# A change to a kernel

A Trainium2 kernel in Tile. Each change is traced through the code before it is run; then its result is given, and at the end why.

## The inputs

From the reference program:

~~~python
D_MODEL = 1024
BATCH = 1
SEQ = 256
DEPTH = 2
N_MIXERS = 2
N_SSM_LAYERS = (DEPTH + 1) // 2
N_ATTN_LAYERS = DEPTH // 2
SSM_WIDTH = D_MODEL
SSM_GROUP = 16
SSM_GROUPS = SSM_WIDTH // SSM_GROUP
SSM_STATE = 64
DT_MIN = 1e-3
DT_MAX = 1e-1
HEAD_DIM = 128
N_HEADS = D_MODEL // HEAD_DIM
ATTN_WIDTH = N_HEADS * HEAD_DIM
ROT_DIM = HEAD_DIM // 4
ROPE_THETA = 500000.0
MOBA_BLOCK = 256
MOBA_TOPK = 3
Q_CHUNK = 128
NORM_EPS = 1e-6
kernel_name = "hybrid_s5_moba_interleaved"
_drawn_inputs = setup_inputs
def setup_inputs(seed: int = 0) -> dict:
    key = jax.random.key(seed)
    ks = jax.random.split(key, 20)
    f32 = jnp.float32
    na, nb = N_SSM_LAYERS, N_ATTN_LAYERS
    G, P, C = SSM_GROUPS, SSM_STATE, SSM_GROUP
    x = jax.random.normal(ks[0], (BATCH, SEQ, D_MODEL), f32)
    norm_g = 1.0 + 0.02 * jax.random.normal(ks[1], (DEPTH, D_MODEL), f32)
    ssm_w_in = jax.random.normal(ks[2], (na, D_MODEL, 2 * SSM_WIDTH), f32) * D_MODEL ** -0.5
    ssm_a_re = -0.5 + 0.01 * jax.random.normal(ks[3], (na, G, P), f32)
    ssm_a_im = (jnp.pi * jnp.arange(P, dtype=f32))[None, None, :] + 0.01 * jax.random.normal(ks[4], (na, G, P), f32)
    ssm_log_dt = jax.random.uniform(ks[5], (na, G), f32, minval=float(np.log(DT_MIN)), maxval=float(np.log(DT_MAX)))
    ssm_b_re = jax.random.normal(ks[6], (na, G, P, C), f32) * (2 * C) ** -0.5
    ssm_b_im = jax.random.normal(ks[7], (na, G, P, C), f32) * (2 * C) ** -0.5
    ssm_c_re = jax.random.normal(ks[8], (na, G, C, P), f32) * P ** -0.5
    ssm_c_im = jax.random.normal(ks[9], (na, G, C, P), f32) * P ** -0.5
    ssm_d = jax.random.normal(ks[10], (na, SSM_WIDTH), f32)
    ssm_w_glu = jax.random.normal(ks[11], (na, SSM_WIDTH, SSM_WIDTH), f32) * SSM_WIDTH ** -0.5
    ssm_b_glu = 0.01 * jax.random.normal(ks[12], (na, SSM_WIDTH), f32)
    ssm_w_out = jax.random.normal(ks[13], (na, SSM_WIDTH, D_MODEL), f32) * SSM_WIDTH ** -0.5
    attn_w_in = jax.random.normal(ks[14], (nb, D_MODEL, 4 * ATTN_WIDTH), f32) * D_MODEL ** -0.5
    attn_q_gain = 1.0 + 0.02 * jax.random.normal(ks[15], (nb, HEAD_DIM), f32)
    attn_k_gain = 1.0 + 0.02 * jax.random.normal(ks[16], (nb, HEAD_DIM), f32)
    attn_w_out = jax.random.normal(ks[17], (nb, ATTN_WIDTH, D_MODEL), f32) * ATTN_WIDTH ** -0.5
    return {"x": x, "norm_g": norm_g, "ssm_w_in": ssm_w_in, "ssm_a_re": ssm_a_re,
            "ssm_a_im": ssm_a_im, "ssm_log_dt": ssm_log_dt, "ssm_b_re": ssm_b_re,
            "ssm_b_im": ssm_b_im, "ssm_c_re": ssm_c_re, "ssm_c_im": ssm_c_im,
            "ssm_d": ssm_d, "ssm_w_glu": ssm_w_glu, "ssm_b_glu": ssm_b_glu,
            "ssm_w_out": ssm_w_out, "attn_w_in": attn_w_in, "attn_q_gain": attn_q_gain,
            "attn_k_gain": attn_k_gain, "attn_w_out": attn_w_out}
def setup_inputs(seed=0):
    import zlib
    import numpy as np
    out = dict(_drawn_inputs(seed))
    spreads = {}
    factors = {'norm_g': 7.234,
     'ssm_a_re': 8.0,
     'ssm_a_im': 3.15,
     'ssm_log_dt': 3.205,
     'ssm_b_re': 4.369,
     'ssm_b_im': 4.462,
     'ssm_c_re': 4.43,
     'ssm_c_im': 4.402,
     'ssm_b_glu': 8.0,
     'attn_q_gain': 8.0,
     'attn_k_gain': 8.0}
    for name, (base, spread) in spreads.items():
        noise = np.random.default_rng([zlib.crc32(name.encode()), seed]).standard_normal(out[name].shape)
        drawn = base * np.exp(spread * noise) if base else spread * noise
        out[name] = __import__('jax').numpy.asarray(drawn.astype(out[name].dtype))
    for name, factor in factors.items():
        out[name] = (out[name] * factor).astype(out[name].dtype)
    return out
~~~

## The kernel

This version passes the check below. Parts that the changes do not touch are left out, as marked.

~~~python
import math
from contextlib import ExitStack, contextmanager
import numpy as np
import concourse.bass as bass
import concourse.tile as tile
from concourse import mybir
from concourse._compat import with_exitstack
import concourse._compat as _compat
def _warn_once_fixed(msg, *args, **kwargs):
    pass
_compat.warn_once_per_call_stack = _warn_once_fixed
_compat.log.warn_once_per_call_stack = _warn_once_fixed
F = mybir.dt.float32
FR = mybir.dt.float32r
I32 = mybir.dt.int32
AF = mybir.ActivationFunctionType
OP = mybir.AluOpType
ADD, SUB, MUL, MAX, MIN = OP.add, OP.subtract, OP.mult, OP.max, OP.min
D = 1024
S = 256
NG, NC, NP = 64, 16, 64
T = 4
M = S // T
H = 8
HD = 128
ROT = 32
EPS = 1e-6
MAGIC = 12582912.0
TWO_PI = float(np.float32(6.2831845))
C_ID, C_PM, C_MK, C_M, C_K, C_CS, C_SG, C_I16, C_RE, C_RU = 0, 128, 192, 320, 384, 388, 516, 518, 534, 536
C_N = 792
def constants():
    c = np.zeros((128, C_N), np.float32)
    c[:, C_ID:C_ID + 128] = np.eye(128)
    for g in range(NG):
        fq, j = divmod(g, 32)
        jp, j2 = divmod(j, 2)
        c[g, C_PM + jp * 4 + fq * 2 + j2] = 1.0
    q, k = np.arange(128)[:, None], np.arange(128)[None, :]
    c[:, C_MK:C_MK + 128] = np.where(k <= q, 0.0, -1e30)
# ... lines 41 to 59 left out
class Program:
    MARK = {"PE": 0, "DVE": 1, "ACT": 2, "POOL": 3, "SP": 4}
    ISSUE = {"SP": 620, "ACT": 650, "POOL": 1050}
    def __init__(self, sbuf, psum, paper):
        self.sbuf, self.psum, self.paper = sbuf, psum, paper
        self.ops, self.seen = [], {}
        self.turn, self.sizes, self.stand, self.last, self.prev, self.users, self.got = {}, {}, {}, {}, {}, {}, {}
        self.open, self.gone, self.log = None, set(), []
    def tile(self, shape, dt=F, name=None, bufs=1, psum=False):
# ... lines 69 to 74 left out
        t = self.paper.dram_tensor(f"{slot}_as_{k}", (128, size), dt).ap()
# ... lines 76 to 84 left out
    def real(self, x):
        if not hasattr(x, "tensor") or x.tensor.name not in self.stand:
            return x
        name = x.tensor.name
        if name not in self.got:
            slot, dt, size, psum = self.stand[name]
            self.got[name] = (self.psum if psum else self.sbuf).tile([128, size], dt, name=slot)
        t = self.got[name]
        y = bass.AP(tensor=t.tensor, offset=x.offset, ap=[list(d) for d in x.ap])
        return y if y.dtype == x.dtype else y.bitcast(x.dtype)
    def engine(self, handle, name):
        prog = self
        class Handle:
            def __getattr__(self, method):
                return lambda *a, **k: prog.add(handle, name, method, a, k)
        return Handle()
    @staticmethod
    def region(x):
        row = int(np.prod(x.tensor.shape[1:]))
        p, f = divmod(int(x.offset), row)
        idx = np.zeros(1, np.int64) + f
        for step, n in list(x.ap)[1:]:
            if step:
                idx = (idx[:, None] + step * np.arange(n)[None, :]).ravel()
        bits = np.zeros(row, np.uint8)
        bits[idx] = 1
        return x.tensor.name, p, p + x.ap[0][1], int.from_bytes(np.packbits(bits).tobytes(), "big")
    def add(self, handle, eng, method, a, k):
        aps = [x for x in a if hasattr(x, "tensor")] + [v for q, v in k.items() if hasattr(v, "tensor") and q not in ("out", "accum_out")]
        outs = [k[q] for q in ("out", "accum_out") if q in k]
        if "out" not in k:
            outs.append(aps.pop(0))
        onchip = lambda x: x.tensor.name in self.stand
        n = lambda x: int(np.prod(x.shape[1:]))
        out = outs[-1]
        psum = any(onchip(x) and self.stand[x.tensor.name][3] for x in aps + outs)
# ... lines 121 to 158 left out
        if eng == "PE":
            rows, m = aps[0].shape[0], n(aps[0])
            cycles = 2 * rows if method == "transpose" else n(aps[1]) * (1 if aps[0].dtype == FR else 4)
            first = int(aps[0].offset) // int(np.prod(aps[0].tensor.shape[1:]))
            op.parts.append((first, rows, max(1, 128 // m), cycles * rows / 128))
            op.columns = sum(w / min(side, sum(q[:2] == (f, r) for q in op.parts)) for f, r, side, w in op.parts)
        if eng == "ACT" and not dma:
            f = a[2] if len(a) > 2 else AF.Copy
            op.table = {AF.Silu: 0, AF.Sin: 0, AF.Gelu_apprx_tanh: 1, AF.Exp: 2}.get(f)
        if dma:
            run = out.ap[-1][1] if len(aps[0].ap) > 1 else 1
            run = min(aps[0].ap[-1][1], out.ap[-1][1]) if aps[0].ap[-1][0] == 1 else 1
            op.nbytes = int(np.prod(out.shape)) * 4 * (1 if run * 4 >= 512 else 2)
        for x, w in [(x, False) for x in aps] + [(x, True) for x in outs]:
            if not onchip(x):
                continue
# ... lines 175 to 196 left out
    def fixed(self):
        self.chain = {}
        yield
        self.chain = None
    @contextmanager
    def group(self):
        self.grouping, self.open = True, None
        yield
        self.grouping, self.open = False, None
    def lag(self, a, b, kind):
        if kind < 0:
            return None
        if a.nbytes:
            return 1000
        if a.eng == b.eng:
            return SAME[a.eng] if kind else 0
        return LAG.get((a.eng, b.eng), 70)
    def lay(self, after, way, forth):
        ops = self.ops
        left, ready = [0] * len(ops), [0.0] * len(ops)
        for row in after:
            for j, _ in row:
                left[j] += 1
        free = {e: 549.0 if e == "SP" else 550.0 for e in self.MARK}
        wait = {e: [o.i for o in ops if o.eng == e and not left[o.i]] for e in self.MARK}
        dma = hwdge = swdge = 0.0
        start, stop = [0.0] * len(ops), [0.0] * len(ops)
        table, columns = None, {}
        for _ in ops:
            t, e = min((max(free[e], min(ready[i] for i in w)), e) for e, w in wait.items() if w)
            able = [i for i in wait[e] if ready[i] <= t]
            i = max(able, key=lambda i: (way[i] - (4000 if ops[i].table not in (None, table) else 0), -i))
            o = ops[i]
            wait[e].remove(i)
# ... lines 231 to 234 left out
            if e == "PE" and forth:
                left_over, at = cost, t
                while left_over > 0:
                    tick = int(at // TICK)
                    pace = 1 if columns.get(tick - 1, 0) >= BUSY else 2
                    part = min(left_over, ((tick + 1) * TICK - at) / pace + 1e-6)
                    columns[tick] = columns.get(tick, 0) + o.columns * part / cost
                    left_over -= part
                    at += part * pace
                cost = at - t
            if o.nbytes and e != "POOL":
# ... lines 246 to 262 left out
    def order(self):
# ... lines 264 to 275 left out
        for _ in range(ROUNDS):
            start, stop = self.lay(succ, way, True)
            if best is None or max(stop) < best[0]:
                best = (max(stop), way)
            self.log.append((max(stop), 0))
            way = self.lay(pred, stop, False)[1]
        way = self.nudged(best[1], NUDGES)
        self.start, stop = self.lay(succ, way, True)
        self.log.append((max(stop), 0))
        return sorted(ops, key=lambda o: (self.start[o.i], o.i))
    def nudged(self, way, seeds):
        way, n = np.array(way), len(self.ops)
        engine = np.array([self.MARK[o.eng] for o in self.ops])
# ... lines 289 to 298 left out
    def emit(self):
        for o in self.order():
            for handle, method, a, k in o.calls:
                getattr(handle, method)(*map(self.real, a), **{q: self.real(v) for q, v in k.items()})
TICK, BUSY = 10240 / 3, 3600
SAME = {"PE": 0, "DVE": 127, "ACT": 140, "POOL": 95, "SP": 0}
LAG = {("ACT", "PE"): 250, ("ACT", "POOL"): 170, ("DVE", "ACT"): 128, ("DVE", "PE"): 230, ("DVE", "POOL"): 155,
       ("PE", "ACT"): 196, ("PE", "DVE"): 196}
ROUNDS = 6
NUDGES = (
)
WARM = 14
POOL_LO = range(8, 18)
ROT_B = (0, 1, 2, 3)
ROT_A, ROT_I, ROT_G = (1, 2, 3), (1, 2, 3), (1, 2, 3)
LATE = 3
NX, NP_, NZ, NT, NS = 3, 2, 3, 2, 3
TURNS = 3
N2 = 2
EV = ()
EV_G = ()
YZ_G = True
YL_G = ()
ADD_G = ()
PB_G = ()
HALVES = False
GLU_K = (0, 4, 1, 5, 2, 6, 3, 7)
@with_exitstack
def body(ctx: ExitStack, tc: tile.TileContext, x, norm_g, w_in1, a_re, a_im, log_dt, b_re, b_im,
# ... lines 328 to 330 left out
    prog = Program(ctx.enter_context(tc.tile_pool(name="sb", bufs=1)),
                   ctx.enter_context(tc.tile_pool(name="psum", bufs=1, space=bass.MemoryType.PSUM)),
                   type(nc)("TRN2", target_bir_lowering=False, num_devices=1))
    V, A, G = prog.engine(nc.vector, "DVE"), prog.engine(nc.scalar, "ACT"), prog.engine(nc.gpsimd, "POOL")
    PE, SP = prog.engine(nc.tensor, "PE"), prog.engine(nc.sync, "SP")
    tile_ = prog.tile
    def ap(t, off, dims):
        return bass.AP(tensor=t.tensor, offset=t.offset + off, ap=[list(d) for d in dims])
    def tt(e, o, a, b, op):
        e.tensor_tensor(out=o, in0=a, in1=b, op=op)
    def stt(e, o, a, s, b, op0, op1):
        e.scalar_tensor_tensor(o, a, s, b, op0=op0, op1=op1)
    def ts(e, o, a, s1, s2=None, op0=MUL, op1=None):
        if op1 is None:
            e.tensor_scalar(o, a, s1, None, op0=op0)
        else:
            e.tensor_scalar(o, a, s1, s2, op0=op0, op1=op1)
    def act(o, i, f=AF.Copy, **k):
        A.activation(o, i, f, **k)
    def bc(a, shape):
        return a.to_broadcast(shape)
    def acc():
        return tile_([128, 512], F, name="acc", bufs=2, psum=True)
    def uz():
        return tile_([128, 512], F, name="uz", bufs=2, psum=True)
    def wide():
        return tile_([128, 1024], F, name="wide", bufs=2, psum=True)
    plan = []
    raw, whl = {}, {}
    def plan_rows(w, width, col0, k):
        plan.append(ap(w, k * 128 * width + col0, [[width, 128], [1, 1024]]))
    def plan_n(w, width, col0):
        plan.append(ap(w, col0, [[width, 128], [128 * width, 8], [1, 128]]))
    def plan_cols(w, width, col0, k):
        plan.append(ap(w, 2 * k * 128 * width + col0, [[width, 128], [128 * width, 2], [1, 512]]))
# ... lines 366 to 382 left out
    AHEAD = 4
    def load_to(n):
        while state["load"] < min(n, len(plan)):
# ... lines 386 to 392 left out
            elif len(src.ap) == 4:
                dst = dst.rearrange("p (k f n) -> p k f n", k=2, f=2)
                for k in range(2):
                    SP.dma_start(dst[:, k], src[:, k])
                continue
            SP.dma_start(dst, src)
    def split_part(i, c0, c1):
        if i not in whl:
            load_to(i + 1)
            own = i < 16 or i % 2
            whl[i] = (tile_([128, 1024], FR, name="zh" if own else "X", bufs=NZ if own else NX),
                      tile_([128, 1024], FR, name="zl" if own else "xp", bufs=NZ if own else NP_))
        hi, lo = (w[:, c0:c1] for w in whl[i])
        act(hi, raw[i][:, c0:c1])
        tt(G if i in POOL_LO else V, lo, raw[i][:, c0:c1], hi.bitcast(F), SUB)
    def split_to(n):
        while state["split"] < min(n, len(plan)):
            i = state["split"]
            state["split"] += 1
            if i == 1:
                for c in (0, 512):
                    split_part(i, c, c + 512)
            elif i:
                split_part(i, 0, 1024)
            load_to(i + AHEAD)
    def mm3(o, lt, rt, start, stop):
        (lh, ll), (rh, rl) = lt, rt
        with prog.group():
            PE.matmul(o, lh, rh, start=start, stop=False)
            PE.matmul(o, lh, rl, start=False, stop=False)
            PE.matmul(o, ll, rh, start=False, stop=stop)
    _n = [0]
    def tmp(n, bufs=1):
        return tile_([128, 1024], F, name=n, bufs=bufs)
    def small(shape, dt=F):
        _n[0] += 1
        return tile_(shape, dt, name=f"s{_n[0]}")
# ... lines 430 to 435 left out
    for q in range(WARM):
        PE.matmul(pw0[:, 0:128], warm, warm, start=True, stop=True)
    nat = tile_([128, 5120], F, name="Y")
    an = nat[:64, 4608:4864].rearrange("p (r d q) -> p r d q", r=2, d=2)
# ... lines 440 to 444 left out
    def x_load(q, i, c0, c1):
        q.dma_start(x8[:, i, c0:c1], ap(x, i * 128 * D + c0, [[D, 128], [1, c1 - c0]]))
    def w_load(i, k):
        src = plan[i]
        if i not in raw:
            raw[i] = tile_([128, 1024], F, name="wr", bufs=AHEAD)
            state["load"] = i + 1
        SP.dma_start(raw[i].rearrange("p (k f n) -> p k f n", k=2, f=2)[:, k], src[:, k])
    G.dma_start(vn, ap(norm_g, 0, [[128, 16], [1, 128]]))
    with prog.fixed():
        w_load(0, 0)
        A.dma_start(cst[:, :C_PM], consts[:, :C_PM])
        x_load(SP, 0, 0, 256)
        x_load(A, 1, 0, 256)
        w_load(0, 1)
        x_load(SP, 0, 256, 512)
        x_load(SP, 1, 256, 512)
        w_load(1, 0)
        w_load(1, 1)
        x_load(SP, 0, 512, 1024)
        x_load(SP, 1, 512, 1024)
        SP.dma_start(cst[:, C_PM:], consts[:, C_PM:])
        bn = nat[:64, 0:3072].rearrange("p (r q c) -> p r q c", r=3, c=16)
        cn = nat[:, 3072:4608].rearrange("p (b r q) -> p b r q", b=8, r=3)
        for r, w in enumerate((b_re, b_im, b_re)):
            if r < 2:
                load_to(min(3 + r, AHEAD))
            SP.dma_start(bn[:, r].rearrange("p q c -> p (q c)"), ap(w, 0, [[1024, 64], [1, 1024]]))
        for r, w in enumerate((c_re, c_im, c_re)):
            SP.dma_start(cn[:, :, r], ap(w, 0, [[64, 128], [8192, 8], [1, 64]]))
    G.dma_start(ldn, ap(log_dt, 0, [[1, 64], [1, 1]]))
    for r, w in enumerate((a_re, a_im)):
# ... lines 477 to 480 left out
    for ct in range(4):
        j2, f = divmod(ct, 2)
        G.dma_start(dk[32 * ct + 16:32 * ct + 32], ap(d_skip, 512 * f + 16 * j2, [[1, 16], [32, 16]]))
    ident = cst[:, C_ID:C_ID + 128]
    perm = cst[:64, C_PM:C_PM + 64]
    mask = cst[:, C_MK:C_MK + 128]
    sgn, nsgn = cst[:, C_SG:C_SG + 1], cst[:, C_SG + 1:C_SG + 2]
    def rstd(ss, n, both=False):
        w = ss.shape[-1]
        ms = small([128, w])
        ts(V, ms, ss, 1.0 / n, EPS, MUL, ADD)
        r = small([128, w])
        G.tensor_tensor(out=r, in0=ms, in1=bc(mhalf, [128, w]), op=OP.pow)
        return (ms, r) if both else r
# ... lines 495 to 500 left out
    def x_turn8(k):
        p = wide() if k in (0, 1, 3, 5, 7) else px[0]
        px[0] = p
        p = p[:, S * (k % 2):S * (k % 2) + S]
        with prog.group():
            for i in range(2):
                PE.transpose(p[:, 128 * i:128 * i + 128], x8[:, i, 128 * k:128 * k + 128], ident)
        pm = p.rearrange("p (m s) -> p s m", s=4)
        hv, lv = (xx[:, k].rearrange("p (s m) -> p s m", s=4) for xx in (xh, xl))
        act(hv, pm, AF.Copy, scale=vec[:, k:k + 1])
        stt(V, lv, pm, vec[:, k:k + 1], hv.bitcast(F), MUL, SUB)
    px = [None]
    with prog.fixed():
        split_part(0, 0, 512)
        x_turn8(0)
# ... lines 516 to 525 left out
    ss1 = small([128, 2])
    junk = tmp("t2", N2)
    for i in range(2):
        A.activation(junk, x8[:, i], AF.Square, accum_out=ss1[:, i:i + 1])
# ... lines 530 to 535 left out
    V.tensor_copy(rum, pv0[:, 8:10])
    sa, sb, sx = tmp("t1", 2), tmp("t2", N2), tmp("X", NX)
    def cut(t, o, *dims):
        n = int(np.prod(dims))
        v = t[:, o:o + n]
        if len(dims) == 2:
            return v.rearrange("p (a b) -> p a b", a=dims[0])
        if len(dims) == 3:
            return v.rearrange("p (a b c) -> p a b c", a=dims[0], b=dims[1])
        return v
    lx, n1, n2, r1, r2, p1, dt, th, num, den, dn, iv, nr = (cut(sa, 64 * q, 64) for q in range(13))
    ts(V, lx, pt[:, 128:192], -87.0, 88.0, MAX, MIN)
    L = small([128, 2, 64])
    ts(V, n1, lx, 1.0 / math.log(2.0), MAGIC, MUL, ADD)
    act(L.rearrange("p a b -> p (a b)"), pt[:, 0:128])
    ts(V, n2, n1, MAGIC, op0=SUB)
# ... lines 552 to 560 left out
    LD = cut(sa, 832, 2, 64)
    tt(V, LD, L, bc(dt[:, None, :], [128, 2, 64]), MUL)
    act(th, LD[:, 0], AF.Tanh, scale=0.5)
    tau = small([128, 64])
    ts(V, tau, LD[:, 1], 1.0 / (2.0 * math.pi))
    an2 = cut(sb, 0, 2, 4, 64)
    kv = cst[:, C_K:C_K + 4]
    tt(V, an2[:, 1], bc(tau[:, None, :], [128, 4, 64]), bc(kv[:, :, None], [128, 4, 64]), MUL)
    ts(V, an2[:, 0], an2[:, 1], 0.25, op0=ADD)
    ar = cut(sx, 0, 2, 4, 64)
    ts(V, ar, an2, MAGIC, MAGIC, ADD, SUB)
    tt(V, an2, an2, ar, SUB)
    act(ar, an2, AF.Sin, scale=TWO_PI)
    ts(V, den, th, -1.0, 1.0, MUL, ADD)
    V.reciprocal(num, den)
    mg = small([128, 4, 64])
    stt(V, mg[:, 3], th, 1.0, num, ADD, MUL)
    tt(V, mg[:, 2], mg[:, 3], mg[:, 3], MUL)
    tt(V, mg[:, 0:2], mg[:, 2:4], bc(mg[:, 2:3], [128, 2, 64]), MUL)
    apw = small([128, 2, 4, 64])
    tt(V, apw, ar, bc(mg[:, None], [128, 2, 4, 64]), MUL)
    sq = cut(sx, 512, 2, 64)
    tt(V, sq, L, L, MUL)
    tt(V, dn, sq[:, 0], sq[:, 1], ADD)
    V.reciprocal(iv, dn)
    ts(V, nr, apw[:, 0, 3], -1.0, op0=ADD)
# ... lines 587 to 594 left out
    m1, m2 = cut(sb, 512, 2, 3, 64), cut(sx, 0, 2, 3, 64)
    for ri, m in ((0, m1), (1, m2)):
        tt(V, m, apw[:, :, 1:4], bc(ax[:, ri, 3][:, None, None, :], [128, 2, 3, 64]), MUL)
    tt(V, ax[:, 0, 0:3], m1[:, 0], m2[:, 1], SUB)
    tt(V, ax[:, 1, 0:3], m1[:, 1], m2[:, 0], ADD)
    bt = tile_([128, 2, 64, 16], F, name="BW")
    ct_ = tile_([128, 2, 64, 16], F, name="yT")
    bst, bsw, cst_, csw = bt[:, 0], bt[:, 1], ct_[:, 0], ct_[:, 1]
    def b_turn():
        for d, r in ((bst, 0), (bsw, 1)):
            p = wide()
            pv = p.rearrange("p (c i) -> p c i", c=16)
            for c in range(16):
                PE.transpose(pv[:, c], bn[:, r:r + 2, :, c].rearrange("p r q -> p (r q)"), perm)
            act(d, pv.rearrange("p c i -> p i c"), AF.Copy, scale=(1.0 if r == 0 else sgn))
    def c_turn():
        for d, r in ((cst_, 0), (csw, 1)):
            p = wide()
            for b in range(8):
                PE.transpose(p[:, 128 * b:128 * b + 128], cn[:, b, r:r + 2].rearrange("p r q -> p (r q)"), ident)
            pv = p.rearrange("p (f jp j c) -> p jp f j c", f=2, j=2, c=16)
            dv = d.rearrange("p (jp f j) c -> p jp f (j c)", f=2, j=2)
            for f in range(2):
                act(dv[:, :, f], pv[:, :, f].rearrange("p jp j c -> p jp (j c)"), AF.Copy, scale=(nsgn if r == 0 else 1.0))
    XT = {}
    X = {}
    def x_table(b):
        i = slice(16 * b, 16 * b + 16)
        sh = [128, 16, 4, 16]
        t, X[b] = tmp("tb", NT), tmp("X", NX)
        v = lambda t: t.rearrange("p (i s c) -> p i s c", i=16, s=4)
        aw = lambda ri: bc(ax[:, ri, :, i].rearrange("p s i -> p i s")[:, :, :, None], sh)
        tt(V, v(X[b]), aw(0), bc(bst[:, i][:, :, None, :], sh), MUL)
        tt(G, v(t), aw(1), bc(bsw[:, i][:, :, None, :], sh), MUL)
        tt(G if b in ADD_G else V, X[b], X[b], t, ADD)
    def x_turn(b):
        XT[b] = tile_([128, 8, 128], F, name="xp", bufs=NP_)
        for h in range(2):
            p = acc()
            for q in range(4):
                o = 512 * h + 128 * q
                PE.transpose(p[:, 128 * q:128 * q + 128], X[b][:, o:o + 128], ident)
            act(XT[b][:, 4 * h:4 * h + 4].rearrange("p a b -> p (a b)"), p)
    dm = small([128, 16, 16])
    tt(G, dm, bc(dk[:, :, None], [128, 16, 16]), bc(cst[:, C_I16:C_I16 + 16][:, None, :], [128, 16, 16]), MUL)
    UA = {}
    def u_step(hf, k):
        if k == 0:
            UA[hf] = [uz(), uz()]
        n = 4 * hf + k // 2
        split_to(n + 2)
        wh, wl = (w[:, 512 * (k % 2):512 * (k % 2) + 512] for w in whl[n])
        for e in range(2):
            lh, ll = (xx[:, k, 128 * e:128 * e + 128] for xx in (xh, xl))
            mm3(UA[hf][e], (lh, ll), (wh, wl), k == 0, k == 7)
    U = tile_([128, 16, 128], F, name="U2")
    def u_turn(hf):
        um = tile_([128, 16, 4, 16], F, name="um")
        far, near = (tile_([128, 1024], F, name="st", bufs=NS) for _ in range(2))
        for e in range(2):
            act(far[:, 512 * e:512 * e + 512], UA[hf][e], AF.Copy, scale=rum[:, e:e + 1])
        for q in range(2):
            for f in range(2):
                SP.dma_start(near.rearrange("p (e q x) -> p q e x", e=2, q=2)[64 * f:64 * f + 64, q],
                             far.rearrange("p (e f x) -> p f e x", e=2, f=2)[64 * q:64 * q + 64, f])
        act(um, near.rearrange("p (s j c) -> p j s c", s=4, c=16))
        for b in range(2):
            p = acc()
            for q in range(4):
                j = 8 * b + 2 * q
                PE.transpose(p[:, 128 * q:128 * q + 128], um[:, j:j + 2].rearrange("p j s c -> p (j s c)"), ident)
            jp = 8 * hf + 4 * b
            act(U[:, jp:jp + 4].rearrange("p a b -> p (a b)"), p)
    turns = {}
    a4 = small([128, 32])
    quarter = small([128, 1])
    G.memset(quarter, TWO_PI / 4)
    t4 = small([128, 32])
    def rotations(q):
        sh = [128, 8, M]
        mv = cst[:, C_M:C_M + M]
        EC, ES = turns[q] = [tile_(sh, F, name=n, bufs=TURNS) for n in ("EC", "ES")]
        if q in ROT_A:
            for j in range(8):
                act(ES[:, j], mv, AF.Copy, scale=t4[:, 8 * q + j:8 * q + j + 1])
        else:
            tt(G, ES, bc(t4[:, 8 * q:8 * q + 8][:, :, None], sh), bc(mv[:, None, :], sh), MUL)
        turn = tile_(sh, F, name="ys", bufs=2)
        if q in ROT_I:
            act(turn, ES, AF.Copy, bias=MAGIC)
            if q in ROT_G:
                act(turn, turn, AF.Copy, bias=-MAGIC)
                tt(G, ES, turn, ES, SUB)
            else:
                stt(V, ES, turn, MAGIC, ES, SUB, SUB)
        else:
            ts(V, turn, ES, MAGIC, MAGIC, ADD, SUB)
            tt(G if q in ROT_G else V, ES, turn, ES, SUB)
        if q in ROT_B:
            act(EC, ES, AF.Abs)
        else:
            ts(V, EC, ES, 0.0, op0=OP.abs_max)
        act(EC, EC, AF.Sin, scale=-TWO_PI, bias=quarter)
        act(ES, ES, AF.Sin, scale=-TWO_PI)
    for h in range(2):
        ln = slice(64 * h, 64 * h + 64)
        act(t4[ln], tau[ln].rearrange("p (x j) -> p x j", j=2)[:, :, h], AF.Copy, scale=4.0)
        act(a4[ln], mg[ln, 0].rearrange("p (x j) -> p x j", j=2)[:, :, h])
    def y_table(b):
        i = slice(16 * b, 16 * b + 16)
        sh = [128, 16, 4, 16]
        t, y = tmp("tb", NT), Y[:, i, 4:0:-1]
        v = lambda t: t.rearrange("p (i s c) -> p i s c", i=16, s=4)
        aw = lambda ri: bc(apw[:, ri, :, i].rearrange("p s i -> p i s")[:, :, :, None], sh)
        act(Y[:, i, 0], cst_[:, i])
        tt(V, y, aw(0), bc(cst_[:, i][:, :, None, :], sh), MUL)
        tt(G, v(t), aw(1), bc(csw[:, i][:, :, None, :], sh), MUL)
        tt(G if b + 4 in ADD_G else V, y, y, v(t), SUB)
    def k_table(b):
        p = acc()
        for jl in range(4):
            with prog.group():
              for f in range(2):
                for j2 in range(2):
                    i = jl * 4 + f * 2 + j2
                    ct = 2 * j2 + f
                    xv = X[b].rearrange("p (i x) -> p i x", i=16)
                    PE.matmul(p[32 * ct:32 * ct + 32, 64 * jl:64 * jl + 64], xv[:, i, 32:64],
                              Y[:, 16 * b + i, 0:4].rearrange("p k c -> p (k c)"), start=True, stop=True)
        pv = p[:, 0:256].rearrange("p (j k) -> p j k", j=4)
        x = slice(4 * b, 4 * b + 4)
        act(KS[:, x, 16:64], pv[:, :, 16:64])
        tt(V, KS[:, x, 0:16], pv[:, :, 0:16], dm[:, x], ADD)
    vts = {}
    def ssm_in(b):
        p = wide()
        for ri in range(2):
            for jl in range(4):
                for f in range(2):
                  with prog.group():
                    for j2 in range(2):
                        r = (ri + j2) % 2
                        o = 512 * r + (jl * 2 + f) * 64
                        rows = slice(64 * j2, 64 * j2 + 64)
                        PE.matmul(p[rows, o:o + 64], XT[b][rows, 2 * jl + f, 64 * r:64 * r + 64],
                                  U[rows, 4 * b + jl, 64 * f:64 * f + 64], start=True, stop=True)
        vts[b] = p
    PSTS = {}
    def rotate(b):
        ec, es = (t.rearrange("p a b -> p (a b)") for t in turns[b])
        dz = tile_([128, 8, M], F, name="D0", bufs=2)
        act(dz, bc(a4[:, 8 * b:8 * b + 8][:, :, None], [128, 8, M]))
        A.activation(dz[:, :, 0:1], dz[:, :, 0:1], AF.Copy, scale=0.0)
        d0 = dz.rearrange("p a b -> p (a b)")
        sh = [128, 2, 512]
        v = lambda t: t.rearrange("p (r x) -> p r x", r=2)
        q = v(vts[b])
        t1, t2, t3 = tmp("t1", 2), tmp("t2", N2), tmp("t3")
        if b in EV:
            act(t3, vts[b])
            q = v(t3)
        tt(V, v(t1), q, bc(ec[:, None, :], sh), MUL)
        tt(G if b in EV_G else V, v(t2), q[:, ::-1], bc(es[:, None, :], sh), MUL)
        tt(V, v(t1)[:, 0], v(t1)[:, 0], v(t2)[:, 0], ADD)
        tt(V, v(t1)[:, 1], v(t1)[:, 1], v(t2)[:, 1], SUB)
        for ri in range(2):
            V.tensor_tensor_scan(v(t2)[:, ri], d0, v(t1)[:, ri], 0.0, op0=MUL, op1=ADD)
        tt(V, v(t1), v(t2), bc(ec[:, None, :], sh), MUL)
        tt(G, v(t3), v(t2)[:, ::-1], bc(es[:, None, :], sh), MUL)
        pb = t2
        G.memset(pb.rearrange("p (g m) -> p g m", m=M)[:, :, 0:1], 0.0)
        m4 = lambda t: t.rearrange("p (r g m) -> p r g m", r=2, m=M)
        tt(G if b in PB_G else V, m4(pb)[:, 0, :, 1:], m4(t1)[:, 0, :, :M - 1], m4(t3)[:, 0, :, :M - 1], SUB)
        tt(G if b in PB_G else V, m4(pb)[:, 1, :, 1:], m4(t1)[:, 1, :, :M - 1], m4(t3)[:, 1, :, :M - 1], ADD)
        st = tile_([128, 4, 2, 128], F, name="st", bufs=NS)
        for j2 in range(2):
            for ri in range(2):
                SP.dma_start(st[64 * ri:64 * ri + 64, :, j2],
                                  v(pb)[64 * j2:64 * j2 + 64, ri].rearrange("p (a x) -> p a x", a=4))
        PSTS[b] = st
    yT = None
    def ssm_out(b):
        p = wide()
        for j2 in range(2):
            rows = slice(64 * j2, 64 * j2 + 64)
            for jl in range(4):
                jp = 4 * b + jl
                with prog.group():
                  for part in range(2):
                    for f in range(2):
                        o = p[64 * f:64 * f + 64, j2 * 512 + jl * 64:j2 * 512 + jl * 64 + 64]
                        if part == 0:
                            lt, rt = U[rows, jp, 64 * f:64 * f + 64], W[rows, 2 * jp + f]
                        else:
                            lt = PSTS[b][:, jl, j2, 64 * f:64 * f + 64]
                            rt = Y[:, jp * 4 + f * 2 + j2, 1:5].rearrange("p k c -> p (k c)")
                        PE.matmul(o, lt, rt, start=(part == 0), stop=(part == 1))
        ys = tile_([128, 4, 8, 16], F, name="ys", bufs=2)
        for j2 in range(2):
            act(ys[:, :, j2::2], p[:, 512 * j2:512 * j2 + 256].rearrange("p (j t c) -> p t j c", j=4, t=4))
        q = acc()
        for t in range(4):
            PE.transpose(q[:, 128 * t:128 * t + 128], ys[:, t].rearrange("p j c -> p (j c)"), ident)
        for f in range(2):
            n = 4 * f + b
            act(yT[:, n].rearrange("p (m t) -> p t m", t=4),
                q.rearrange("p (t f m) -> p t f m", t=4, f=2)[:, :, f], AF.Gelu_apprx_tanh)
    def w_table(hf):
        Wv = W.rearrange("p (jp f) x -> p jp f x", f=2)
        jp = slice(8 * hf, 8 * hf + 8)
        for s in range(4):
            for ct in range(4):
                j2, f = divmod(ct, 2)
                n = (4 - s) * 16
                SP.dma_start(Wv[64 * j2 + 16 * s:64 * j2 + 16 * s + 16, jp, f, 16 * s:64],
                                  KS[32 * ct + 16:32 * ct + 32, jp, 0:n])
    zz = tile_([128, 8, S], F, name="zz")
    def z_pair(m):
        p = uz()
        for n in (2 * m, 2 * m + 1):
            split_to(8 + n + 2)
            hi, lo = whl[8 + n]
            for k in range(8):
                o = slice(128 * k, 128 * k + 128)
                mm3(p[:, S * (n % 2):S * (n % 2) + S], (hi[:, o], lo[:, o]), (xh[:, k], xl[:, k]), k == 0, k == 7)
        zv = zz[:, 2 * m:2 * m + 2].rearrange("p a b -> p (a b)")
        tt(V, zz[:, 2 * m:2 * m + 2].rearrange("p a (m s) -> p a s m", s=4), p.rearrange("p (a s m) -> p a s m", a=2, s=4),
           bc(rrow.rearrange("p (m s) -> p s m", s=4)[:, None], [128, 2, 4, 64]), MUL)
        act(zv, zv, AF.Silu)
    b_turn()
    pr = acc()
    for i in range(2):
        PE.transpose(pr[:, 128 * i:128 * i + 128], bc(rs1[:, i:i + 1], [128, 128]), ident)
    rrow = tile_([128, S], F, name="rrow")
    act(rrow, pr[:, :S])
    for k in range(8):
        u_step(0, k)
    u_turn(0)
    for k in range(8):
        u_step(1, k)
    u_turn(1)
    c_turn()
    Y = tile_([128, 64, 5, 16], F, name="Y")
    KS = tile_([128, 16, 64], F, name="um")
    for b in range(4):
        x_table(b)
        x_turn(b)
        y_table(b)
        k_table(b)
        if b == 3:
            W = tile_([128, 32, 64], F, name="BW")
            G.memset(W, 0.0)
            for h in range(2):
                w_table(h)
            yT = tile_([128, 8, S], F, name="yT")
            ssm_out(0)
        rotations(b)
        ssm_in(b)
        rotate(b)
        z_pair(b)
    for b in range(1, 4):
        ssm_out(b)
    yh = tile_([128, 8, S], FR, name="ah")
    yl = tile_([128, 8, S], FR, name="al")
    for b in range(4):
        for n in (b, 4 + b):
            act(yh[:, n], yT[:, n])
            tt(G if b in YL_G else V, yl[:, n], yT[:, n], yh[:, n].bitcast(F), SUB)
    for n in range(8):
        if YZ_G:
            tt(G, yT[:, n], yT[:, n], zz[:, n], MUL)
        else:
            stt(V, yT[:, n], yT[:, n], 0.5, zz[:, n], MUL, MUL)
    late = tile_([128, 5120], F, name="Y")
    h1 = late[:, 2048:4096].rearrange("p (i d) -> p i d", i=2)
    for i in range(2):
        SP.dma_start(h1[:, i], ap(x, i * 128 * D, [[D, 128], [1, D]]))
    gts = {}
    hb = tile_([128, 8], F, name="hb")
    ts(V, hb, vec[:, 16:24], 0.5)
    def glu_tile(n):
        p = (uz, wide)[n % 2]()
        split_to(16 + n + 2)
        hi, lo = whl[16 + n]
        for k in GLU_K:
            o = slice(128 * k, 128 * k + 128)
            mm3(p[:, :S], (hi[:, o], lo[:, o]), (yh[:, k], yl[:, k]), k == GLU_K[0], k == GLU_K[-1])
        tg = tile_([128, 1024], F, name="st", bufs=NS)[:, :S]
        act(tg, p[:, :S], AF.Tanh, scale=0.5, bias=hb[:, n:n + 1])
        split_gated(n, tg, 1.0, yT[:, n], ADD, 0.5 if YZ_G else 1.0)
    def split_gated(n, a, s, b, op0, w=1.0):
        gt = tile_([128, 512], F, name="D0", bufs=2)[:, :S]
        stt(V, gt, a, s, b, op0, MUL)
        if n == 0:
            gts["h"] = tile_([128, 8, S], FR, name="U2")
            gts["l"] = tile_([128, 8, S], FR, name="BW")
        gh, gl = gts["h"][:, n], gts["l"][:, n]
# ... lines 892 to 894 left out
        else:
            act(gh, gt, AF.Copy, scale=w)
            stt(V, gl, gt, w, gh.bitcast(F), MUL, SUB)
        gts[n] = (gh, gl)
    def out_step(n, base, acc_, c, i, c0, c1):
        hi, lo = whl[base + n]
        gh, gl = gts[n]
        t, cs = slice(128 * i, 128 * i + 128), slice(512 * c + c0, 512 * c + c1)
        mm3(acc_, (gh[:, t], gl[:, t]), (hi[:, cs], lo[:, cs]), n == 0, n == 7)
    def out_product(base, halves):
# ... lines 905 to 909 left out
        for n in range(8 - LATE):
            split_to(base + n + 2)
            for part in parts:
                out_step(n, base, *part)
        for part in parts:
            for n in range(8 - LATE, 8):
                split_to(min(base + n + 2, base + 8))
                out_step(n, base, *part)
            yield part
    for n in range(8):
        glu_tile(n)
    ss2 = tile_([128, 5], F, name="ss2")
    jk = tmp("t2", N2)[:, :512]
    hh = tile_([128, 8, S], FR, name="ah")
    hl = tile_([128, 8, S], FR, name="al")
    for j, (oa, c, i, lo, hi) in enumerate(out_product(24, HALVES)):
# ... lines 926 to 928 left out
        if i:
            for n in range(4 * c + lo // 128, 4 * c + hi // 128):
                if n % 2 == 0:
                    p2 = wide()
                p = p2[:, S * (n % 2):S * (n % 2) + S]
                with prog.group():
                    for j in range(2):
                        PE.transpose(p[:, 128 * j:128 * j + 128], h1[:, j, 128 * n:128 * n + 128], ident)
                if n % 2:
                    for m in (n - 1, n):
                        g, p = vec[:, 8 + m:9 + m], p2[:, S * (m % 2):S * (m % 2) + S]
                        act(hh[:, m], p, AF.Copy, scale=g)
                        stt(V, hl[:, m], p, g, hh[:, m].bitcast(F), MUL, SUB)
    ssum = tile_([128, 2], F, name="ssum")
    tt(V, ssum, ss2[:, 0:2], ss2[:, 2:4], ADD)
    if HALVES:
        tt(V, ssum[:, 1:2], ssum[:, 1:2], ss2[:, 4:5], ADD)
    ms2, rs2 = rstd(ssum, D, True)
    em = tile_([128, 2], F, name="em")
    ts(V, em, ms2, EPS)
    qkg = tile_([128, 2, 32], F, name="qkg")
    gcol = tile_([128, 2], F, name="gcol")
    for r, g in enumerate((q_gain, k_gain)):
        SP.dma_start(qkg[:, r], ap(g, 0, [[0, 128], [1, 32]]))
        SP.dma_start(gcol[:, r:r + 1], ap(g, 0, [[1, 128], [1, 1]]))
    G.memset(gcol[0:32], 1.0)
    rt = tile_([128, 2, 2, 2, 32], F, name="rt")
    for r in range(2):
        g = qkg[:, r]
        for i in range(2):
            cs = cst[:, C_CS + 64 * i:C_CS + 64 * i + 64]
            tt(V, rt[:, r, i, 0], cs[:, 0:32], g, MUL)
            gv = g.rearrange("p (a b) -> p a b", a=2)[:, ::-1]
            tt(V, rt[:, r, i, 1].rearrange("p (a b) -> p a b", a=2),
               cs[:, 32:64].rearrange("p (a b) -> p a b", a=2), gv, MUL)
    QT = tile_([128, H, 128], F, name="yT")
    KT = tile_([128, H, 128], F, name="zz")
    VV = tmp("tb", NT)
    def chunk(ci, base):
        ps = [(acc, uz)[ci % 2]() for _ in range(2)]
        for k in range(8):
            if k % 2 == 0:
                split_to(base + k // 2 + 2)
            hi, lo = whl[base + k // 2]
            cs = slice((k % 2) * 512, (k % 2) * 512 + 512)
            for i in range(2):
                t = slice(128 * i, 128 * i + 128)
                mm3(ps[i], (hh[:, k, t], hl[:, k, t]), (hi[:, cs], lo[:, cs]), k == 0, k == 7)
        return ps
    QP, KP, VP = {}, {}, {}
    def pair(shape, *names, bufs=1):
        return [tile_(shape, FR, name=n, bufs=bufs) for n in names]
    def parts(hl, x, p, g):
        hi, lo = (t[x] for t in hl)
        act(hi, p, AF.Copy, scale=g)
        stt(V, lo, p, g, hi.bitcast(F), MUL, SUB)
    def qk_chunk(ps, r, half, dst):
        if r:
            KP[half] = pair([128, 4, S], *(("U2", "BW"), ("um", "t3"))[half])
        else:
            QP[half] = pair([128, 4, 128], "EC", "ES", bufs=TURNS)
        for i in range(2):
# ... lines 991 to 1000 left out
            tt(V, n, pv, bc(rr[:, :, None], [128, 4, HD]), MUL)
            sh = [128, 4, 32]
            ra, rb = small_t(sh), small_t(sh)
            tt(V, ra, n[:, :, 0:32], bc(rt[:, r, i, 0][:, None, :], sh), MUL)
            sh2 = [128, 4, 2, 16]
            for a in range(2):
                tt(V, rb[:, :, 16 * a:16 * a + 16], n[:, :, 16 - 16 * a:32 - 16 * a],
                   bc(rt[:, r, i, 1, 16 * a:16 * a + 16][:, None, :], [128, 4, 16]), MUL)
            tt(V, n[:, :, 0:32], ra, rb, ADD)
            p = wide()
# ... lines 1011 to 1013 left out
            if i == 0:
                act(dst[:, 4 * half:4 * half + 4], p, AF.Copy, scale=g)
            if r:
                parts(KP[half], np.s_[:, :, 128 * i:128 * i + 128], p, g)
# ... lines 1018 to 1020 left out
    def small_t(shape):
        _m[0] += 1
        return tile_(shape, F, name="sm" + "_".join(map(str, shape[1:])), bufs=4)
    OT = late[:, :2048].rearrange("p (h s) -> p h s", h=H)
    def head(h):
        sc = wide()
        half, hq = divmod(h, 4)
        PE.matmul(sc[:, 0:128], QT[:, h], KT[:, h], start=True, stop=True)
        mm3(sc[:, 128:384], [t[:, hq] for t in QP[half]], [t[:, hq] for t in KP[half]], True, True)
        s = tile_([128, 1024], F, name="t1", bufs=2)[:, :384].rearrange("p (a b) -> p a b", a=3)
        sv = sc[:, 0:384].rearrange("p (b k) -> p b k", b=3)
        tt(V, s[:, 0:3:2], sv[:, 0:3:2], bc(mask[:, None, :], [128, 2, 128]), ADD)
# ... lines 1033 to 1038 left out
        sm = small_t([128, 2])
        A.activation(s[:, 0], s[:, 0], AF.Exp, bias=nm[:, 0:1], scale=HD ** -0.5, accum_out=sm[:, 0:1])
        A.activation(s[:, 1:3], s[:, 1:3], AF.Exp, bias=nm[:, 1:2], scale=HD ** -0.5, accum_out=sm[:, 1:2])
        iv_ = small_t([128, 2])
        V.reciprocal(iv_, sm)
# ... lines 1044 to 1046 left out
        for b in range(3):
            PE.transpose(p[:, 128 * b:128 * b + 128], s[:, b], ident)
        pt_ = tmp("t2", N2)[:, :128]
        act(pt_, p[:, 256:384])
        pp = pair([128, 512], "ys", bufs=2)[0]
# ... lines 1052 to 1054 left out
        o = p[:, 512:768]
        vs = slice(128 * hq, 128 * hq + 128)
        mm3(o, [t[:, vs] for t in VP[half]], (ph, pl), True, False)
        PE.matmul(o[:, 128:256], VV[:, 128 * h:128 * h + 128], pt_, start=False, stop=True)
        act(OT[:, h], o)
    for half in range(2):
# ... lines 1061 to 1065 left out
        parts(VP[half], np.s_[:], ps[0], rs2[:, 0:1])
        act(VV[:, 512 * half:512 * half + 512], ps[1], AF.Copy, scale=rs2[:, 1:2])
        for h in range(4):
            head(4 * half + h)
# ... lines 1070 to 1074 left out
    for n in range(8):
# ... lines 1076 to 1078 left out
        for k in range(8):
            o = slice(128 * k, 128 * k + 128)
            mm3(p[:, :S], (hi[:, o], lo[:, o]), (hh[:, k], hl[:, k]), k == 0, k == 7)
        z2 = tmp("t2", N2)[:, :S]
        tt(V, z2, p[:, :S], rrow, MUL)
        tg = tile_([128, 1024], F, name="st", bufs=NS)[:, :S]
        act(tg, z2, AF.Tanh, scale=0.5)
        stt(V, z2, tg, 1.0, z2, ADD, MUL)
        split_gated(n, OT[:, n], 0.5, z2, MUL)
    for oa, c, i, lo, hi in out_product(64, True):
        hv = h1[:, i, 512 * c + lo:512 * c + hi]
        tt(V, hv, oa, hv, ADD)
        (SP if i else A).dma_start(ap(out, i * 128 * D + 512 * c + lo, [[D, 128], [1, hi - lo]]), hv)
    prog.emit()
_INS = ["x", "norm_g", "ssm_w_in", "ssm_a_re", "ssm_a_im", "ssm_log_dt", "ssm_b_re", "ssm_b_im",
        "ssm_c_re", "ssm_c_im", "ssm_d", "ssm_w_glu", "ssm_b_glu", "ssm_w_out",
        "attn_w_in", "attn_q_gain", "attn_k_gain", "attn_w_out"]
def kernel(**inputs):
# ... lines 1097 to 1100 left out
    for name in _INS:
        a = np.ascontiguousarray(inputs[name])
        arrays[f"in_{name}_dram"] = a
        args.append(nc.dram_tensor(f"in_{name}_dram", a.shape, mybir.dt.from_np(a.dtype), kind="ExternalInput").ap())
    c = constants()
    arrays["consts_dram"] = c
    args.append(nc.dram_tensor("consts_dram", c.shape, F, kind="ExternalInput").ap())
    args.append(nc.dram_tensor("out_0_dram", (1, S, D), F, kind="ExternalOutput").ap())
    with tile.TileContext(nc) as tc:
        body(tc, *args)
    r = _run(nc, [arrays], core_ids=[0])
    return r.results[0]["out_0_dram"]
~~~

## The check

Each version is built for the chip and then run in the instruction-level simulator with its race detector on. The run must end, and the outputs must be finite and agree with the reference within bounds. A version can fail by a data race, a semaphore race, a deadlock, NaN or inf, wrong values, a read of memory that it has not written, or a refusal by the build. The simulator fills memory that was never written with NaN and refuses most reads of bytes that still belong to an earlier tile. Tile gives a tile its slot at its first write; tiles of one tag take their slots in the order in which the code first writes them, while other ready work may be reordered; a deadlock over slots is found when the kernel is built.

## Change 1, to the kernel above

~~~diff
--- before.py
+++ after.py
@@ -698,8 +698,9 @@
         act(ES, ES, AF.Sin, scale=-TWO_PI)
     for h in range(2):
         ln = slice(64 * h, 64 * h + 64)
-        act(t4[ln], tau[ln].rearrange("p (x j) -> p x j", j=2)[:, :, h], AF.Copy, scale=4.0)
-        act(a4[ln], mg[ln, 0].rearrange("p (x j) -> p x j", j=2)[:, :, h])
+        of = lambda t: t.rearrange("p (x f j) -> p x f j", f=2, j=2)[:, :, h]
+        act(t4[ln].rearrange("p (x j) -> p x j", j=2), of(tau[ln]), AF.Copy, scale=4.0)
+        act(a4[ln].rearrange("p (x j) -> p x j", j=2), of(mg[ln, 0]))
     def y_table(b):
         i = slice(16 * b, 16 * b + 16)
         sh = [128, 16, 4, 16]
@@ -730,14 +731,14 @@
         p = wide()
         for ri in range(2):
             for jl in range(4):
-                for f in range(2):
-                  with prog.group():
+                with prog.group():
                     for j2 in range(2):
-                        r = (ri + j2) % 2
-                        o = 512 * r + (jl * 2 + f) * 64
-                        rows = slice(64 * j2, 64 * j2 + 64)
-                        PE.matmul(p[rows, o:o + 64], XT[b][rows, 2 * jl + f, 64 * r:64 * r + 64],
-                                  U[rows, 4 * b + jl, 64 * f:64 * f + 64], start=True, stop=True)
+                        for f in range(2):
+                            r = (ri + j2) % 2
+                            o = 512 * r + (jl * 2 + j2) * 64
+                            rows = slice(64 * j2, 64 * j2 + 64)
+                            PE.matmul(p[64 * f:64 * f + 64, o:o + 64], XT[b][rows, 2 * jl + f, 64 * r:64 * r + 64],
+                                      U[rows, 4 * b + jl, 64 * f:64 * f + 64], start=True, stop=True)
         vts[b] = p
     PSTS = {}
     def rotate(b):
@@ -767,28 +768,28 @@
         tt(G if b in PB_G else V, m4(pb)[:, 0, :, 1:], m4(t1)[:, 0, :, :M - 1], m4(t3)[:, 0, :, :M - 1], SUB)
         tt(G if b in PB_G else V, m4(pb)[:, 1, :, 1:], m4(t1)[:, 1, :, :M - 1], m4(t3)[:, 1, :, :M - 1], ADD)
         st = tile_([128, 4, 2, 128], F, name="st", bufs=NS)
-        for j2 in range(2):
+        for f in range(2):
             for ri in range(2):
-                SP.dma_start(st[64 * ri:64 * ri + 64, :, j2],
-                                  v(pb)[64 * j2:64 * j2 + 64, ri].rearrange("p (a x) -> p a x", a=4))
+                SP.dma_start(st[64 * ri:64 * ri + 64, :, f],
+                             v(pb)[64 * f:64 * f + 64, ri].rearrange("p (a x) -> p a x", a=4))
         PSTS[b] = st
     yT = None
     def ssm_out(b):
         p = wide()
-        for j2 in range(2):
-            rows = slice(64 * j2, 64 * j2 + 64)
-            for jl in range(4):
-                jp = 4 * b + jl
-                with prog.group():
-                  for part in range(2):
-                    for f in range(2):
-                        o = p[64 * f:64 * f + 64, j2 * 512 + jl * 64:j2 * 512 + jl * 64 + 64]
-                        if part == 0:
-                            lt, rt = U[rows, jp, 64 * f:64 * f + 64], W[rows, 2 * jp + f]
-                        else:
-                            lt = PSTS[b][:, jl, j2, 64 * f:64 * f + 64]
-                            rt = Y[:, jp * 4 + f * 2 + j2, 1:5].rearrange("p k c -> p (k c)")
-                        PE.matmul(o, lt, rt, start=(part == 0), stop=(part == 1))
+        for jl in range(4):
+            jp = 4 * b + jl
+            with prog.group():
+                for part in range(2):
+                    for j2 in range(2):
+                        rows = slice(64 * j2, 64 * j2 + 64)
+                        for f in range(2):
+                            o = p[64 * f:64 * f + 64, j2 * 512 + jl * 64:j2 * 512 + jl * 64 + 64]
+                            if part == 0:
+                                lt, rt = U[rows, jp, 64 * f:64 * f + 64], W[rows, 2 * jp + f]
+                            else:
+                                lt = PSTS[b][:, jl, f, 64 * j2:64 * j2 + 64]
+                                rt = Y[:, jp * 4 + f * 2 + j2, 1:5].rearrange("p k c -> p (k c)")
+                            PE.matmul(o, lt, rt, start=(part == 0), stop=(part == 1))
         ys = tile_([128, 4, 8, 16], F, name="ys", bufs=2)
         for j2 in range(2):
             act(ys[:, :, j2::2], p[:, 512 * j2:512 * j2 + 256].rearrange("p (j t c) -> p t j c", j=4, t=4))
~~~

### Trace

1. The hunks, in order.
- Hunk 1: `t4` and `a4` ([128, 32]) are filled from `tau` and `mg[:, 0]` with a new view `p (x f j)`, half `h` now selecting `f` instead of `j`. ScalarE, SBUF only.
- Hunk 2, `ssm_in`: the group now holds four matmuls (j2, f). Output partitions become `64*f`, output columns `512*r + (jl*2 + j2)*64` of a `wide` PSUM tile (two banks). Operand slices are unchanged.
- Hunk 3, `rotate`: the DMA loop variable is renamed j2 to f; the slices of `st` and `pb` are the same.
- Hunk 4, `ssm_out`: loop order becomes jl, part, j2, f, with eight matmuls a group. `lt` becomes `PSTS[b][:, jl, f, 64*j2:...]`. The outputs `o` and the start/stop flags keep their formulas.

2. Hunk 1, indices. The group index used elsewhere is `jp * 4 + f * 2 + j2`. The view `(x f j)` with f=2, j=2 gives x=16=jp. `[:, :, h]` yields [64, 16, 2], matching `t4[ln]` viewed as `(x j)`. So `t4[half h, 2*jp + j2]` holds group `jp*4 + h*2 + j2`. Before, `t4[half h, 2*jp + f]` held group `jp*4 + f*2 + h`. Both halves and all 32 columns are written, so `rotations` and `dz` read nothing unwritten. The values of `tau` on partition halves are the same source as before, since `ln` is unchanged.

3. Does `rotate` see a matching layout? `rotations(q)` reads columns `8*q + j`, that is jp = 4q + jl, j = 2*jl + j2. The new `ssm_in` column slot inside a bank is `jl*2 + j2`, and the partition half is f. With b=1, jl=2, j2=1, f=0: slot 5, table column 13, jp=6, group 25. `XT[1][64:128, 4]` is transpose block 4 of `X[1]`, columns 512 to 639, local groups 8 and 9, rows 64:128 being local 9, global 25. They agree.

4. Coverage and banks in `ssm_in`. For ri=0: j2=0 has r=0, bank 0, columns 128*jl..+64; j2=1 has r=1, bank 1, columns 512+128*jl+64..+64. For ri=1: j2=0 goes to bank 1 at 512+128*jl, j2=1 to bank 0 at 128*jl+64. Both partition halves are written each time, so all 1024 columns on 128 partitions are covered. Every matmul has `start=True, stop=True`; a start clears bits only, so earlier results keep their data.

5. Can two row tiles write one bank and quadrant together in `ssm_in`? The Trainium skill, PSUM — Partial Sum Buffer, states that TensorE writes from different row tiles of one tiling mode into the same bank and quadrant collide, while different column tiles may share a bank. Inside a group the two row tiles use different banks, through `r = (ri + j2) % 2`. Across groups of one ri, row tile 0 always uses bank ri and row tile 64 the other. The turn is at ri=0, jl=3 to ri=1, jl=0: the last two matmuls are rows 64:128 into bank 1 on partitions 0:64, then 64:128; the next is rows 0:64 into bank 1, partitions 0:64. Before the change a row tile always wrote its own partition half (`p[rows, ...]`), so this pairing could not arise. Now it does: different row tiles, same bank, same quadrants, separated by one matmul in written order, with no data dependency between them. Whether other PE work falls between depends on `order`, `lay` and `add`, which are partly left out. This is a possible bank conflict, not a certain one.

6. Hunk 3. `v(pb)[64*f:..., ri]` has 512 columns, split a=4 into [4, 128], each 128 being (j2, m). It lands in `st[64*ri:..., jl, f]` as (j2, m). All four (f, ri) pieces are written, so `st` is full. `PSTS[b][:, jl, f, 64*j2:64*j2+64]` then selects group (jl, f, j2) with partitions (ri, state), and `rt` uses `jp*4 + f*2 + j2`. The pairing is consistent.

7. Hunk 4, accumulation flags. One group, jl=0, runs:
- part 0, j2=0, f=0: bank 0, partitions 0:64, columns 0:64, start.
- part 0, j2=0, f=1: bank 0, partitions 64:128, start.
- part 0, j2=1, f=0 and f=1: bank 1, columns 512:576, both halves, start.
- part 1: the same four outputs, `start=False`.
Each start clears one bank on two quadrants. The four starts hit four distinct bank and half pairs, so none clears the bits of another open sum. Part 1 adds on bits set by part 0. For jl=1 to 3 the starts clear the bits of finished sums only, since `prog.group()` keeps the eight calls in one op and `emit` issues `o.calls` in sequence. Columns written are 0:256 and 512:768, exactly those read by `p[:, 512*j2:512*j2 + 256]`.

8. Row tiles in `ssm_out`. Part 0 uses rows 0:64 for bank 0 and rows 64:128 for bank 1, different banks. Part 1 contracts over all 128 rows and overlaps both row tiles in the array. The last part 0 matmul (rows 64:128, bank 1) is followed by a full-row matmul into bank 0, and the last part 1 matmul by rows 0:64 into bank 0. No pair of disjoint row tiles shares a bank here. The accumulating order holds because the Trainium skill, TensorE: Matmul & The Clock Gate, states that matmuls start and end in program order.

9. Legality. In `ssm_in` the tile position is now row `64*j2`, column `64*f`, so the off-diagonal positions (0,64) and (64,0) appear. The same TensorE page requires only that row and column match the start partitions of the inputs and of the output at 0/32/64/96. `XT[b][rows]` and `U[rows]` start on the same partition, and the output starts at 0 or 64. Each output of 64 fp32 columns lies within a bank. No tile, tag or size is added, so slots and space are unaffected.

10. Back to step 5, with the bytes. The earlier matmul writes columns 960:1024 on partitions 0:64, the later writes 512:576 on partitions 0:64. The bytes are disjoint, so only a bank-level check between row tiles can flag it. Such writes get queue order only, and no printed line puts a wait between them. All four blocks b have this turn, and bank 0 has the mirror case: rows 0:64 at ri=0, rows 64:128 at ri=1, four matmuls apart. The matmul between the bank 1 pair uses rows 64:128 again, and a load of new weights on rows 0:64 does not conflict with it. Nothing printed therefore forces the earlier write to finish. The Trainium skill does not say how the simulator judges such overlap. A PE instruction that waits could separate them, but that rests on the unseen schedule.

11. Weighing. Values, coverage and flags trace correctly in steps 2 to 9, so no certain fault is found. The one new hazard is the bank 1 pair at the ri turn: the comment-free `r = (ri + j2) % 2` protects each group, but not the boundary between ri=0 and ri=1, where the partition split that protected it has been removed. It recurs four times and no printed line closes it. The forecast is a PSUM bank conflict between row tiles in `ssm_in`, with a pass as the close alternative if the schedule separates those groups.

Verdict before the run: it fails with a data race (chance of passing: 45 in 100).

### Result

The version failed with a data race.

~~~text
PsumBankConflict: PSUM bank conflict (core 0): PE WRITE(wide_1_626) and the earlier PE WRITE(wide_1_626) both use PSUM bank 5, partitions 0-31, and nothing orders them: the earlier instruction is PE instruction #246 and engine PE is only synchronized with PE instructions through #231. PSUM collision: two Tensor Engine matmuls from different row tiles (stationary operands at SBUF partitions 64 and 0, tiling mode 64x64) write the same PSUM bank quadrant (partitions 0-63 and 0-63) without ordering. The PE array runs different row tiles of one tiling mode concurrently; on trn2 this is NRT error 1004 (PSUM_COLLISION) at 4 or more fp32 columns per matmul and silently wrong sums at 1-2 columns.
Prior Instruction I-648 :  PE Matmult out=[dt.float32@wide_1_626_set+960:[[1024, 64], [1, 64]]] in=[dt.float32@U2_0_555_set+131456:[[2048, 64], [1, 64]], dt.float32@xp_0_619_set+66368:[[1024, 64], [1, 64]]] start_tensor_calc=True stop_tensor_calc=True tile_size=(64, 64) tile_position=(64, 0) 
Current Instruction I-654 :  PE Matmult out=[dt.float32@wide_1_626_set+512:[[1024, 64], [1, 64]]] in=[dt.float32@U2_0_555_set:[[2048, 64], [1, 64]], dt.float32@xp_0_619_set+64:[[1024, 64], [1, 64]]] start_tensor_calc=True stop_tensor_calc=True tile_size=(64, 64) tile_position=(0, 0) 
~~~

## Trying a fix

Step 5 found this. The prior write, `wide_1_626` +960 at `tile_position=(64, 0)`, is ri=0, jl=3, j2=1, f=0; the current one, +512 at `(0, 0)`, is ri=1, jl=0, j2=0, f=0. A repair can give each row tile its own bank, and `rotate` must then read that layout.

~~~diff
--- before.py
+++ after.py
@@ -736,5 +736,5 @@
                         for f in range(2):
                             r = (ri + j2) % 2
-                            o = 512 * r + (jl * 2 + j2) * 64
+                            o = 512 * j2 + (r * 4 + jl) * 64
                             rows = slice(64 * j2, 64 * j2 + 64)
                             PE.matmul(p[64 * f:64 * f + 64, o:o + 64], XT[b][rows, 2 * jl + f, 64 * r:64 * r + 64],
@@ -750,11 +750,15 @@
         sh = [128, 2, 512]
         v = lambda t: t.rearrange("p (r x) -> p r x", r=2)
-        q = v(vts[b])
+        banks = lambda t: t.rearrange("p (j r a m) -> p j r a m", j=2, r=2, a=4)
+        part = lambda t, j: t.rearrange("p (r a j m) -> p j r a m", r=2, a=4, j=2)[:, j]
+        turn = lambda t, j: bc(t.rearrange("p (a j m) -> p j a m", a=4, j=2)[:, j][:, None], [128, 2, 4, M])
+        q = banks(vts[b])
         t1, t2, t3 = tmp("t1", 2), tmp("t2", N2), tmp("t3")
         if b in EV:
             act(t3, vts[b])
-            q = v(t3)
-        tt(V, v(t1), q, bc(ec[:, None, :], sh), MUL)
-        tt(G if b in EV_G else V, v(t2), q[:, ::-1], bc(es[:, None, :], sh), MUL)
+            q = banks(t3)
+        for j in range(2):
+            tt(V, part(t1, j), q[:, j], turn(ec, j), MUL)
+            tt(G if b in EV_G else V, part(t2, j), q[:, j][:, ::-1], turn(es, j), MUL)
         tt(V, v(t1)[:, 0], v(t1)[:, 0], v(t2)[:, 0], ADD)
         tt(V, v(t1)[:, 1], v(t1)[:, 1], v(t2)[:, 1], SUB)
~~~

Rows 0:64 now write only bank 0 and rows 64:128 only bank 1, so no two row tiles share a bank. Offsets r*4 + jl fill eight 64-column slots of each bank. The two passes over j put the products back in the (r, jl, j2, m) order that the scans and DMAs expect, with three free dimensions per operand. The risks are a view that the library refuses, a changed schedule, or an untested value fault elsewhere in the change; all look smaller than the fault removed. Chance of passing: 84 in 100.

The patched version passed the check.

The run confirms that one bank per row tile removes the reported conflict, and that the new view still gives right values; the patched version was not run on a chip. It cures the fault by separating the banks, not by ordering the matmuls. The price is four products instead of two before the scans in each `rotate`. The rest of the change is kept, but no run tested its hunks alone. With `EV = ()`, the patched line `q = banks(t3)` was not run.

## Why change 1 failed

The rule is in the message and in the Trainium skill, PSUM — Partial Sum Buffer: different row tiles of one tiling mode must not write one bank and quadrant together, even at disjoint columns. These matmuls write 64 fp32 columns, so on a chip they would raise the error if they overlap in time (not run on one). The original wrote `p[rows, o:o + 64]`, so each row tile kept its own quadrants.

The trace in hindsight. The forecast was right. Step 5 decided it by naming the turn between ri=0 and ri=1, and step 10 gave the columns. Step 10's "four matmuls apart" for the bank 0 mirror case holds only as the number of matmuls between the last write by rows 0:64 (f=1) and the first by rows 64:128 (f=0), which are in different quadrants. The nearest same-quadrant pairs, such as ri=0, jl=3, j2=0, f=0 and ri=1, jl=0, j2=1, f=0, have five matmuls between them in written order. The patched version removes those pairs too. Step 11 is also too narrow in calling the bank 1 pair "the one new hazard": the bank 0 pairs are new as well. Steps 5 and 10 left the separation to the partly left-out `order`, `lay` and `add`; the result settles that nothing ordered the pair. Step 7's reliance on `prog.group()` rested on left-out lines of `add`.

To carry over. When a change detaches a matmul's output partitions from its operand rows, list bank and quadrant per row tile across group and loop boundaries, not only inside a group. Two row tiles that write one bank quadrant with nothing ordering them can collide even at disjoint columns.
